# A change to a kernel

A Trainium2 kernel in Tile. Each change is traced through the code before it is run; then its result is given, and at the end why.

## The inputs

From the reference program:

~~~python
D_MODEL = 1024
BATCH = 1
SEQ = 1024
DEPTH = 1
CHUNK = 64
GLA_HEADS = 4
GLA_DK = D_MODEL // 2 // GLA_HEADS
GLA_DV = D_MODEL // GLA_HEADS
GLA_QK = GLA_HEADS * GLA_DK
GLA_V = GLA_HEADS * GLA_DV
GLA_GATE_RANK = 16
GLA_TAU = 16.0
SGU_GROUPS = 4
SGU_BLOCK = 128
SGU_WIDTH = D_MODEL
SGU_DG = SGU_WIDTH // SGU_GROUPS
D_FF = -(-8 * D_MODEL // (3 * 256)) * 256
EPS = 1e-6
IN_SPLITS = (GLA_QK, GLA_QK, GLA_V, GLA_V, GLA_GATE_RANK,
             SGU_WIDTH, SGU_WIDTH, D_MODEL, D_MODEL)
D_IN = int(sum(IN_SPLITS))
IN_OFFSETS = tuple(int(o) for o in np.cumsum(IN_SPLITS)[:-1])
kernel_name = "hybrid_gla_sgu_swiglu_sandwich"
_drawn_inputs = setup_inputs
def setup_inputs(seed: int = 0) -> dict:
    key = jax.random.key(seed)
    ks = jax.random.split(key, 20)
    L = DEPTH
    nrm = jax.random.normal
    def gain(k, shape):
        return 1.0 + 0.05 * nrm(k, shape, jnp.float32)
    return {
        "x": nrm(ks[0], (BATCH, SEQ, D_MODEL), jnp.float32),
        "norm_pre_mix": gain(ks[1], (L, D_MODEL)),
        "w_in": nrm(ks[2], (L, D_MODEL, D_IN), jnp.float32) * D_MODEL ** -0.5,
        "w_gate_up": nrm(ks[3], (L, GLA_GATE_RANK, GLA_QK), jnp.float32) * GLA_GATE_RANK ** -0.5,
        "b_gate": 0.01 * nrm(ks[4], (L, GLA_QK), jnp.float32),
        "gla_norm": gain(ks[5], (L, GLA_HEADS, GLA_DV)),
        "sgu_ln_g": gain(ks[6], (L, SGU_GROUPS, SGU_DG)),
        "sgu_ln_b": 0.02 * nrm(ks[7], (L, SGU_GROUPS, SGU_DG), jnp.float32),
        "w_spatial": nrm(ks[8], (L, SGU_GROUPS, SGU_BLOCK, SGU_BLOCK), jnp.float32) * SGU_BLOCK ** -0.5,
        "b_spatial": 1.0 + 0.02 * nrm(ks[9], (L, SGU_GROUPS, SGU_BLOCK), jnp.float32),
        "w_branch_gla": nrm(ks[10], (L, GLA_V, D_MODEL), jnp.float32) * GLA_V ** -0.5,
        "w_branch_sgu": nrm(ks[11], (L, SGU_WIDTH, D_MODEL), jnp.float32) * SGU_WIDTH ** -0.5,
        "w_out": nrm(ks[12], (L, D_MODEL, D_MODEL), jnp.float32) * D_MODEL ** -0.5,
        "norm_post_mix": gain(ks[13], (L, D_MODEL)),
        "norm_pre_ffn": gain(ks[14], (L, D_MODEL)),
        "w_ffn_in": nrm(ks[15], (L, D_MODEL, 2 * D_FF), jnp.float32) * D_MODEL ** -0.5,
        "w_ffn_out": nrm(ks[16], (L, D_FF, D_MODEL), jnp.float32) * D_FF ** -0.5,
        "norm_post_ffn": gain(ks[17], (L, D_MODEL)),
    }
def setup_inputs(seed=0):
    import zlib
    import numpy as np
    out = dict(_drawn_inputs(seed))
    spreads = {}
    factors = {}
    for name, (base, spread) in spreads.items():
        noise = np.random.default_rng([zlib.crc32(name.encode()), seed]).standard_normal(out[name].shape)
        drawn = base * np.exp(spread * noise) if base else spread * noise
        out[name] = __import__('jax').numpy.asarray(drawn.astype(out[name].dtype))
    for name, factor in factors.items():
        out[name] = (out[name] * factor).astype(out[name].dtype)
    return out
~~~

## The kernel

This version passes the check below. Parts that the changes do not touch are left out, as marked.

~~~python
from contextlib import ExitStack
import concourse.bass as bass
import concourse.tile as tile
from concourse import mybir
from concourse.masks import make_identity
from concourse._compat import with_exitstack
F32 = mybir.dt.float32
F32R = mybir.dt.float32r
AF = mybir.ActivationFunctionType
ALU = mybir.AluOpType
PSUM = bass.MemoryType.PSUM
DRAM = bass.MemoryType.DRAM
P = 128
D = 1024
S = 1024
KT = D // P
NT = S // P
HEADS = 4
DK = 128
DV = 256
DFF = 2816
NF = DFF // P
EPS = 1e-6
OQ, OK, OV, OR, OA, OU, OSV, OG1, OG2 = 0, 512, 1024, 2048, 3072, 3088, 4112, 5136, 6160
@with_exitstack
def hybrid_block(ctx, tc, I, out):
    nc = tc.nc
    x = I["x"][0]
    w_in = I["w_in"][0]
    cst = ctx.enter_context(tc.tile_pool(name="cst", bufs=1))
    pa = ctx.enter_context(tc.tile_pool(name="pa", bufs=14))
    pw = ctx.enter_context(tc.tile_pool(name="pw", bufs=4))
    pr = ctx.enter_context(tc.tile_pool(name="pr", bufs=4))
    pl = ctx.enter_context(tc.tile_pool(name="pl", bufs=2))
    px = ctx.enter_context(tc.tile_pool(name="px", bufs=11))
    py = ctx.enter_context(tc.tile_pool(name="py", bufs=2))
    pst = ctx.enter_context(tc.tile_pool(name="pst", bufs=3))
    pm = ctx.enter_context(tc.tile_pool(name="pm", bufs=8))
    ps = ctx.enter_context(tc.tile_pool(name="ps", bufs=4, space=PSUM))
    pt = ctx.enter_context(tc.tile_pool(name="pt", bufs=4, space=PSUM))
    pd = ctx.enter_context(tc.tile_pool(name="pd", bufs=1, space=DRAM))
    def dram(name, shape):
        return pd.tile(shape, F32, tag=name, name=name)
    kd_d = dram("kd_d", [HEADS, P, S])
    u_d = dram("u_d", [KT, P, S])
    o_d = dram("o_d", [KT, P, S])
    g1_d = dram("g1_d", [KT, P, S])
    g2_d = dram("g2_d", [KT, P, S])
    yg_d = dram("yg_d", [KT, P, S])
    ys_d = dram("ys_d", [KT, P, S])
    m_d = dram("m_d", [KT, P, S])
    x1_d = dram("x1_d", [NT, P, D])
    f_d = dram("f_d", [2, NF, P, 512])
    def big(dt, name):
        return pa.tile([P, 4, 512], dt, tag="A", name=name)
    def slot(name, shape=(P, 1024), dt=F32):
        return px.tile(list(shape), dt, tag="X", name=name)
    def load(name, src, shape=(P, 1024)):
        t = pl.tile(list(shape), F32, tag="L", name=name)
        nc.sync.dma_start(out=t, in_=src)
        return t
    def bank(name):
        return ps.tile([P, 512], F32, tag="mm", name=name)
    def tbank(name):
        return pt.tile([P, 512], F32, tag="tp", name=name)
    def small(name, shape):
        return pm.tile(shape, F32, tag="m", name=name)
    def split(hi, lo, src):
        a = nc.scalar.activation(hi, src, AF.Copy)
        return a, nc.vector.tensor_tensor(out=lo, in0=src, in1=hi, op=ALU.subtract)
    def by4(t):
        return t.rearrange("p (a b) -> p a b", a=4)
    def gain(name):
        return load(f"gain_{name}", I[name][0][None, :].broadcast_to([P, 1024]))
    mhalf = cst.tile([P, 8], F32, name="mhalf")
    nc.gpsimd.memset(mhalf, -0.5)
    ident = cst.tile([P, P], F32, name="ident")
    make_identity(nc, ident)
    def power(rs):
        nc.gpsimd.tensor_tensor(out=rs, in0=rs, in1=mhalf[:, : rs.shape[-1]], op=ALU.pow)
    def rsqrt_mean(ss, n, name):
        rs = small(f"rs_{name}", [P, ss.shape[-1]])
        nc.vector.tensor_scalar(out=rs, in0=ss, scalar1=1.0 / n, scalar2=EPS, op0=ALU.mult, op1=ALU.add)
        power(rs)
        return rs
    def prod3(acc, lh, ll, rh, rl, first, last, onto=False):
        nc.tensor.matmul(acc, lhsT=lh, rhs=rh, start=first, stop=False, skip_group_check=onto)
        nc.tensor.matmul(acc, lhsT=lh, rhs=rl, start=False, stop=False, skip_group_check=onto)
        nc.tensor.matmul(acc, lhsT=ll, rhs=rh, start=False, stop=last, skip_group_check=onto)
    class Background:
        def __init__(self):
            self.tasks = []
        def add(self, gen):
            self.tasks.append(gen)
            return gen
        def step(self, n):
            while n > 0 and self.tasks:
                try:
                    next(self.tasks[0])
                    n -= 1
                except StopIteration:
                    self.tasks.pop(0)
        def need(self, gen):
            while any(t is gen for t in self.tasks):
                self.step(1)
        def drain(self):
            while self.tasks:
                self.step(1)
    bg = Background()
    class Operands:
        def __init__(self, name):
            self.name = name
            self.raw = {}
            self.hl = {}
        def quad(self, r, c):
            if (r, c) not in self.raw:
                self.raw[r, c] = big(F32, f"{self.name}raw{r}{c}")
            return self.raw[r, c]
        def put(self, m, src, cols):
            if m not in self.hl:
                self.hl[m] = (big(F32R, f"{self.name}h{m}"), big(F32R, f"{self.name}l{m}"))
            hi, lo = self.hl[m]
            return split(hi[:, :, cols], lo[:, :, cols], src)
        def tile(self, row, tt):
            r = tt // 4
            cols = slice((tt % 4) * P, (tt % 4) * P + P)
            for c in range(2):
                b = tbank(f"tp_{self.name}{tt}{c}")
                for j in range(4):
                    nc.tensor.transpose(b[:, j * P : (j + 1) * P], row[:, (c * 4 + j) * P : (c * 4 + j + 1) * P], ident)
                nc.scalar.activation(self.quad(r, c)[:, :, cols], by4(b), AF.Copy)
        def sum(self, m, x, y, op, cols, eng):
            t = py.tile([P, 4, P], F32, tag="Y", name=f"{self.name}s{m}")
            eng.tensor_tensor(out=t, in0=x[:, :, cols], in1=y[:, :, cols], op=op)
            self.put(m, t, cols)
        def second(self, tt):
            cols = slice((tt % 4) * P, (tt % 4) * P + P)
            self.put(4, self.raw[1, 1][:, :, cols], cols)
            self.sum(2, self.raw[1, 0], self.raw[1, 1], ALU.add, cols, nc.vector)
        def first(self, tt):
            cols = slice((tt % 4) * P, (tt % 4) * P + P)
            self.after = self.put(3, self.raw[0, 0][:, :, cols], cols)
        def sum5(self, tt):
            cols = slice((tt % 4) * P, (tt % 4) * P + P)
            self.sum(5, self.raw[0, 0], self.raw[0, 1], ALU.add, cols, nc.vector)
        def sum1(self, tt):
            cols = slice((tt % 4) * P, (tt % 4) * P + P)
            self.sum(1, self.raw[0, 0], self.raw[1, 1], ALU.add, cols, nc.vector)
        def rest(self):
            a11, a12, a21, a22 = self.raw[0, 0], self.raw[0, 1], self.raw[1, 0], self.raw[1, 1]
            s7 = [slot(f"{self.name}s7{i}", (P, 2, 512)) for i in range(2)]
            self.last = nc.gpsimd.tensor_tensor(out=a21, in0=a21, in1=a11, op=ALU.subtract)
            for i in range(2):
                two = slice(2 * i, 2 * i + 2)
                nc.vector.tensor_tensor(out=s7[i], in0=a12[:, two], in1=a22[:, two], op=ALU.subtract)
            hi, lo = big(F32R, f"{self.name}h6"), big(F32R, f"{self.name}l6")
            self.hl[6] = (hi, lo)
            for i in range(2):
                two = slice(2 * i, 2 * i + 2)
                split(hi[:, two], lo[:, two], a21[:, two])
            hi, lo = big(F32R, f"{self.name}h7"), big(F32R, f"{self.name}l7")
            self.hl[7] = (hi, lo)
            for i in range(2):
                two = slice(2 * i, 2 * i + 2)
                split(hi[:, two], lo[:, two], s7[i])
            self.raw = {}
    ORDER = (4, 2, 3, 5, 1, 6, 7)
    class Pair:
        def __init__(self, name, W, c0, c1, done):
            self.name, self.W, self.c0, self.c1, self.done = name, W, c0, c1, done
            self.w = {}
            self.raw = None
            self.park = {}
            self.out = [None, None]
        def fetch(self):
            self.raw = []
            for k in range(2):
                t = pr.tile([P, 4, 256], F32, tag="raw", name=f"raw_{self.name}{k}")
                rows = self.W[k * 512 : (k + 1) * 512, :].rearrange("(k p) c -> p k c", p=P)
                if self.c1 == self.c0 + P:
                    nc.sync.dma_start(out=t, in_=rows[:, :, self.c0 : self.c0 + 256])
                else:
                    nc.sync.dma_start(out=t[:, :, 0:P], in_=rows[:, :, self.c0 : self.c0 + P])
                    nc.sync.dma_start(out=t[:, :, P:256], in_=rows[:, :, self.c1 : self.c1 + P])
                self.raw.append(t)
        def prepare(self, m, early):
            a, b = self.raw
            w11, w12, w21, w22 = a[:, :, 0:P], a[:, :, P:256], b[:, :, 0:P], b[:, :, P:256]
            ops = {2: (w11,), 5: (w22,), 4: (w21, w11, ALU.subtract), 3: (w12, w22, ALU.subtract),
                   1: (w11, w22, ALU.add), 6: (w11, w12, ALU.add), 7: (w21, w22, ALU.add)}[m]
            src = ops[0]
            if len(ops) == 3:
                src = py.tile([P, 4, P], F32, tag="Y", name=f"wsum_{self.name}{m}")
                eng = nc.gpsimd if early else nc.vector
                eng.tensor_tensor(out=src, in0=ops[0], in1=ops[1], op=ops[2])
            w = pw.tile([P, 2, 4, P], F32R, tag="w", name=f"w_{self.name}{m}")
            split(w[:, 0], w[:, 1], src)
            self.w[m] = w
        def product(self, m, A):
            hi, lo = A.hl[m]
            w = self.w.pop(m)
            base = {6: 3, 7: 1}.get(m)
            acc = self.park[base, "bank"] if base else bank(f"{self.name}_m{m}")
            for k in range(4):
                prod3(acc, w[:, 0, k], w[:, 1, k], hi[:, k], lo[:, k], base is None and k == 0, k == 3, base is not None)
            self.collect(m, acc)
        def collect(self, m, acc):
            pk = self.park
            T1, T2 = slice(0, 512), slice(512, 1024)
            def emit(col, half, in0, in1):
                if self.out[col] is None:
                    self.out[col] = slot(f"{self.name}_o{col}")
                o = self.out[col][:, T2 if half else T1]
                nc.vector.tensor_tensor(out=o, in0=in0, in1=in1, op=ALU.add)
                self.done(self, col, half, o)
# ... lines 216 to 237 left out
    LEAD = 2
# ... lines 239 to 258 left out
        def fetch(self, n):
            while self.fetched < min(n, len(self.order)):
                self.order[self.fetched].fetch()
                self.fetched += 1
        def prepare(self, n):
            while self.ready < min(n, len(self.todo)):
                p, m = self.todo[self.ready]
                self.fetch(self.order.index(p) + 1)
                p.prepare(m, self.ready < self.hold)
                self.ready += 1
        def run(self, n=None, fill=0):
            end = len(self.todo) if n is None else min(len(self.todo), self.at + n)
            while self.at < end:
                p, m = self.todo[self.at]
                self.prepare(self.at + 1 + LEAD)
                if self.at >= self.hold:
                    self.fetch(self.order.index(p) + 2)
                p.product(m, self.A)
                self.at += 1
                bg.step(fill)
    ones = cst.tile([P, 1], F32, name="ones")
    nc.vector.memset(ones, 1.0)
    zero = cst.tile([P, 1], F32, name="zero")
    nc.vector.memset(zero, 0.0)
    later = cst.tile([P, P], F32, name="later")
# ... lines 284 to 288 left out
    laterr = cst.tile([P, P], F32R, name="laterr")
    nc.vector.tensor_copy(laterr, later)
    chunks = cst.tile([P, 2], F32, name="chunks")
# ... lines 292 to 294 left out
    chunksr = cst.tile([P, 2], F32R, name="chunksr")
    nc.vector.tensor_copy(chunksr, chunks)
    decay = cst.tile([P, HEADS, NT * 2], F32, name="decay")
    vecs = cst.tile([P, 24], F32, name="vecs")
    ln_g, ln_b, gn = vecs[:, 0:8], vecs[:, 8:16], vecs[:, 16:24]
    A = Operands("a")
    def norm_tile(tt):
        xt = xts[tt]
        a = slot(f"a_{tt}")
        ss = small(f"ss_{tt}", [P, 1])
        nc.scalar.activation(a, xt, AF.Square, accum_out=ss)
        rs = rsqrt_mean(ss, D, f"a{tt}")
        nc.vector.scalar_tensor_tensor(out=a, in0=xt, scalar=rs, in1=g_pre, op0=ALU.mult, op1=ALU.mult)
        A.tile(a, tt)
    def store(dst, t):
        nc.gpsimd.dma_start(out=dst, in_=t)
    def to_dram(func, dst, base):
        def done(p, col, half, o):
            nc.scalar.activation(o, o, func)
            if (col, half) in ((0, 0), (1, 1)):
                store(dst[base + col], p.out[col])
        return done
    heads = [dict() for _ in range(HEADS)]
    groups = [dict() for _ in range(4)]
    def kq_done(h):
        def done(p, col, half, o):
            if col == 1:
                nc.scalar.activation(o, o, AF.Copy, scale=DK ** -0.5)
            if (col, half) == (0, 0):
                heads[h]["k"], heads[h]["q"] = p.out
                heads[h]["kt"] = bg.add(k_rows(h))
        return done
    def v_done(h):
        def done(p, col, half, o):
            if (col, half) == (0, 0):
                heads[h]["vT"] = p.out
                heads[h]["scan"] = bg.add(scan(h))
        return done
    def r_done(h):
        def done(p, col, half, o):
            nc.scalar.activation(o, o, AF.Silu)
            if (col, half) in ((0, 0), (1, 1)):
                bg.need(heads[h]["scan"])
                t = load(f"ot_{h}{col}", o_d[h * 2 + col])
                nc.vector.tensor_tensor(out=t, in0=t, in1=p.out[col], op=ALU.mult)
                store(yg_d[h * 2 + col], t)
        return done
    def sv_done(g):
        def done(p, col, half, o):
            nc.scalar.activation(o, o, AF.Gelu_apprx_tanh)
            if (col, half) == (0, 0):
                groups[g]["vT"] = p.out
                bg.add(spatial(g))
        return done
# ... lines 349 to 369 left out
        for half in range(2):
# ... lines 371 to 437 left out
    def scan(h):
# ... lines 439 to 442 left out
        def rows(half):
            v[half] = slot(f"v_{h}{half}", (P, 4, DV))
            for q in range(2):
                b = tbank(f"vt_{h}{half}{q}")
                for j in range(2):
                    tt = half * 4 + q * 2 + j
                    for c in range(2):
                        nc.tensor.transpose(b[:, (j * 2 + c) * P : (j * 2 + c + 1) * P],
                                            hd["vT"][c][:, tt * P : (tt + 1) * P], ident)
                nc.scalar.activation(v[half][:, q * 2 : q * 2 + 2, :], b.rearrange("p (a b) -> p a b", a=2), AF.Copy)
                yield
        def update(tt):
            ubs = [tbank(f"u_{h}{tt}{c}") for c in range(2)]
            for j in range(2):
                for c in range(2):
                    part = slice(c * 64, c * 64 + 64)
                    nc.tensor.matmul(ubs[c][:, j * DV : (j + 1) * DV],
                                     lhsT=hd["kk"][part, (tt + j) * P : (tt + j + 1) * P],
                                     rhs=v[(tt + j) // 4][part, (tt + j) % 4, :], start=True, stop=True)
            return ubs
        for half in range(2):
            yield from rows(half)
        on = None
        for tt in range(NT):
# ... lines 467 to 470 left out
            for c in range(2):
                st = pst.tile([P, DV], F32, tag="st", name=f"st_{h}{tt}{c}")
# ... lines 473 to 513 left out
    def mixer_constants():
# ... lines 515 to 518 left out
        wT = cst.tile([P, 4, P], F32, name="wT")
        groups[0]["wT"] = wT
        b = tbank("wspT")
        for g in range(4):
            nc.tensor.transpose(b[:, g * P : (g + 1) * P], wsp[:, g], ident)
        nc.vector.tensor_copy(wT, by4(b))
        nc.vector.memset(wT[64:128, :, 0:64], 0.0)
        yield
        allone = slot("allone", (P, P))
        nc.vector.memset(allone, 1.0)
        rb = tbank("rowsum")
        nc.tensor.matmul(rb, lhsT=allone, rhs=wT.rearrange("p a b -> p (a b)"), start=True, stop=True)
        bsp = slot("bsp", (P, 4, P))
        nc.sync.dma_start(out=bsp, in_=I["b_spatial"][0:1].broadcast_to([P, 4, P]))
        bias = slot("bias", (P, 8, P))
        groups[0]["bias"] = bias
        for ct in range(8):
            g = ct // 2
            nc.vector.scalar_tensor_tensor(out=bias[:, ct], in0=rb[:, g * P : (g + 1) * P],
                                           scalar=ln_b[:, ct : ct + 1], in1=bsp[:, g], op0=ALU.mult, op1=ALU.add)
        yield
    def spatial(g):
        vT = groups[g]["vT"]
        wT, bias = groups[0]["wT"], groups[0]["bias"]
        vns = []
        for half in range(2):
            vn = slot(f"vn_{g}{half}", (P, 4, DV))
            for q in range(2):
                b = tbank(f"st_{g}{half}{q}")
                for j in range(2):
                    tt = half * 4 + q * 2 + j
                    for c in range(2):
                        nc.tensor.transpose(b[:, (j * 2 + c) * P : (j * 2 + c + 1) * P],
                                            vT[c][:, tt * P : (tt + 1) * P], ident)
                mv = small(f"mv_{g}{half}{q}", [P, 2, 2])
                bs = small(f"bs_{g}{half}{q}", [P, 2, 6])
                for j in range(2):
                    nc.vector.bn_stats(out=bs[:, j], in_=b[:, j * DV : (j + 1) * DV])
                    nc.vector.bn_aggr(out=mv[:, j], in_=bs[:, j])
                rs = small(f"rsv_{g}{half}{q}", [P, 2])
                nc.vector.tensor_scalar(out=rs, in0=mv[:, :, 1], scalar1=EPS, scalar2=None, op0=ALU.add)
                power(rs)
                for j in range(2):
                    nc.vector.tensor_scalar(out=vn[:, q * 2 + j], in0=b[:, j * DV : (j + 1) * DV],
                                            scalar1=mv[:, j, 0:1], scalar2=rs[:, j : j + 1], op0=ALU.subtract,
                                            op1=ALU.mult)
                yield
            vns.append(vn)
        yield
        yield
        for half in range(2):
            vn = vns[half]
            ut = load(f"ut_{g}{half}", u_d[g * 2 : g * 2 + 2, :, half * 512 : half * 512 + 512].rearrange("k p t -> p k t"),
                      (P, 2, 512))
            y = slot(f"ys_{g}{half}", (P, 2, 512))
            for c in range(2):
                ct = g * 2 + c
                mb = tbank(f"mx_{g}{half}{c}")
                for j in range(4):
                    nc.tensor.matmul(mb[:, j * P : (j + 1) * P], lhsT=vn[:, j, c * P : (c + 1) * P], rhs=wT[:, g],
                                     start=True, stop=True)
                nc.vector.scalar_tensor_tensor(out=by4(y[:, c]), in0=by4(mb), scalar=ln_g[:, ct : ct + 1],
                                               in1=bias[:, ct : ct + 1, :].broadcast_to([P, 4, P]), op0=ALU.mult,
                                               op1=ALU.add)
                yield
            nc.vector.tensor_tensor(out=y, in0=y, in1=ut, op=ALU.mult)
            store(ys_d[g * 2 : g * 2 + 2, :, half * 512 : half * 512 + 512].rearrange("k p t -> p k t"), y)
    def pair(kind, i):
        off, dst, func = {"su": (OU, u_d, AF.Gelu_apprx_tanh), "g1": (OG1, g1_d, AF.Sigmoid),
                          "g2": (OG2, g2_d, AF.Sigmoid), "v": (OV, None, None), "r": (OR, None, None),
                          "sv": (OSV, None, None), "kq": (OK, None, None)}[kind]
        done = {"kq": kq_done, "v": v_done, "r": r_done, "sv": sv_done}
        d = done[kind](i) if kind in done else to_dram(func, dst, i * 2)
        if kind == "kq":
            return Pair(f"kq{i}", w_in, OK + i * P, OQ + i * P, d)
        return Pair(f"{kind}{i}", w_in, off + i * 256, off + i * 256 + P, d)
    plan = [("su", 0), ("su", 1), ("kq", 0), ("v", 0), ("kq", 1), ("v", 1), ("su", 2), ("kq", 2), ("v", 2), ("su", 3),
            ("kq", 3), ("v", 3), ("g1", 0), ("r", 0), ("sv", 0), ("g1", 1), ("r", 1), ("sv", 1), ("g1", 2), ("r", 2),
            ("sv", 2), ("g1", 3), ("r", 3), ("sv", 3), ("g2", 0), ("g2", 1), ("g2", 2), ("g2", 3)]
    stream = Stream([pair(k, i) for k, i in plan], A, True)
    xts = {}
    with tc.manual_schedule(engines={mybir.EngineType.SP}):
        g_row = slot("g_row", (1, D))
        nc.sync.dma_start(out=g_row, in_=I["norm_pre_mix"][0:1, :])
        for q in (2, 3, 0, 1):
            xx = pa.tile([P, 2, D], F32, tag="A", name=f"xx_{q}")
            for i in range(2):
                tt = q * 2 + i
                nc.sync.dma_start(out=xx[:, i], in_=x[tt * P : (tt + 1) * P, :])
                xts[tt] = xx[:, i]
                if tt == 7:
# ... lines 610 to 615 left out
    for j in range(2):
        b = tbank(f"gb_{j}")
        nc.tensor.matmul(b, lhsT=one_row, rhs=g_row[:, j * 512 : j * 512 + 512], start=True, stop=True)
        nc.vector.tensor_copy(g_pre[:, j * 512 : j * 512 + 512], b)
    for tt in (4, 5, 6, 7, 0, 1, 2, 3):
        norm_tile(tt)
        if tt > 3:
            A.second(tt)
        else:
            A.first(tt)
        if tt == 5:
# ... lines 627 to 632 left out
    for tt in (0, 1, 2, 3):
        A.sum5(tt)
    stream.run(1)
    for tt in (0, 1, 2, 3):
# ... lines 637 to 639 left out
    stream.run(6)
    heads[0]["decays"] = bg.add(decays(*low_rank()))
    stream.run(70, 2)
    bg.add(mixer_constants())
    stream.run(None, 2)
    bg.drain()
    def weights(W, c0, tag):
        ws = []
        for i in range(2):
            raw = pr.tile([P, 4, 256], F32, tag="raw", name=f"raw_{tag}{i}")
            nc.sync.dma_start(out=raw, in_=W[i * 512 : (i + 1) * 512, c0 : c0 + 256].rearrange("(k p) c -> p k c", p=P))
            for j in range(2):
                w = pw.tile([P, 2, 2, 256], F32R, tag="w", name=f"w_{tag}{i}{j}")
                split(w[:, 0], w[:, 1], raw[:, 2 * j : 2 * j + 2])
                ws.append(w)
        return ws
    def col_tile(A, ws, c, half, name):
        acc = bank(name)
        cols = slice(c * P, c * P + P)
        for kt in range(KT):
            hi, lo = A[kt // 4][half]
            w = ws[kt // 2]
            prod3(acc, w[:, 0, kt % 2, cols], w[:, 1, kt % 2, cols], hi[:, kt % 4, :], lo[:, kt % 4, :],
                  kt == 0, kt == KT - 1)
        return acc
    def load_quads(src, name, halves):
        A = [[None, None], [None, None]]
        for half in halves:
            for q in range(2):
                hi, lo = big(F32R, f"{name}h{q}{half}"), big(F32R, f"{name}l{q}{half}")
                A[q][half] = (hi, lo)
                for i in range(2):
                    k0 = q * 4 + i * 2
                    t = load(f"{name}r{q}{half}{i}",
                             src[k0 : k0 + 2, :, half * 512 : half * 512 + 512].rearrange("k p t -> p k t"), (P, 2, 512))
                    split(hi[:, i * 2 : i * 2 + 2], lo[:, i * 2 : i * 2 + 2], t)
        return A
    ysT = load_quads(ys_d, "ys", (0, 1))
    wb = I["w_branch_sgu"][0]
    for j in range(4):
        w = weights(wb, j * 256, f"bs{j}")
        for c in range(2):
            ct = j * 2 + c
            gt = slot(f"g2t_{ct}")
            nc.sync.dma_start(out=gt, in_=g2_d[ct])
            for half in range(2):
                acc = col_tile(ysT, w, c, half, f"bs_{ct}{half}")
                cols = slice(half * 512, half * 512 + 512)
                nc.vector.tensor_tensor(out=gt[:, cols], in0=acc, in1=gt[:, cols], op=ALU.mult)
            store(m_d[ct], gt)
    ygT = load_quads(yg_d, "yg", (1, 0))
    wb = I["w_branch_gla"][0]
    mT = [[None, None], [None, None]]
    for j in range(4):
        w = weights(wb, j * 256, f"bg{j}")
        for half in (1, 0):
            if j % 2 == 0:
                mT[j // 2][half] = (big(F32R, f"mh{j}{half}"), big(F32R, f"ml{j}{half}"))
            hi, lo = mT[j // 2][half]
            for c in range(2):
                ct = j * 2 + c
                acc = col_tile(ygT, w, c, half, f"bg_{ct}{half}")
                gt = slot(f"g1t_{ct}{half}", (P, 2, 512))
                cols = slice(half * 512, half * 512 + 512)
                nc.sync.dma_start(out=gt[:, 0], in_=g1_d[ct, :, cols])
                nc.sync.dma_start(out=gt[:, 1], in_=m_d[ct, :, cols])
                m = py.tile([P, 512], F32, tag="Y", name=f"m_{ct}{half}")
                nc.vector.tensor_tensor(out=m, in0=acc, in1=gt[:, 0], op=ALU.mult)
                nc.vector.tensor_tensor(out=m, in0=m, in1=gt[:, 1], op=ALU.add)
                split(hi[:, ct % 4], lo[:, ct % 4], m)
    def wide_weights(W, rows, j, tag, pools):
        ws = []
        for i in range(0, len(rows), 2):
            raw = pr.tile([P, 2, 512], F32, tag="raw", name=f"raw_{tag}{i}")
            r0 = rows[i] * P
            nc.sync.dma_start(out=raw, in_=W[r0 : r0 + 2 * P, j * 512 : (j + 1) * 512].rearrange("(k p) c -> p k c", p=P))
            for k in range(2):
                pool, tg = pools(rows[i + k])
                w = pool.tile([P, 2, 512], F32R, tag=tg, name=f"w_{tag}{i + k}")
                split(w[:, 0], w[:, 1], raw[:, k])
                ws.append(w)
        return ws
    def scaled_half(mix, ss, acc, j, g):
        cols = slice(j * 512, j * 512 + 512)
        junk = py.tile([P, 512], F32, tag="Y", name="junk")
        nc.scalar.activation(junk, acc, AF.Square, accum_out=ss[:, j : j + 1])
        nc.vector.tensor_tensor(out=mix[:, cols], in0=acc, in1=g[:, cols], op=ALU.mult)
    def both(ss, name):
        nc.vector.tensor_tensor(out=ss[:, 2:3], in0=ss[:, 0:1], in1=ss[:, 1:2], op=ALU.add)
        return rsqrt_mean(ss[:, 2:3], D, name)
    def gain_slot(name):
        t = slot(f"gain_{name}")
        nc.sync.dma_start(out=t, in_=I[name][0:1, :].broadcast_to([P, D]))
        return t
    g_pm = gain_slot("norm_post_mix")
    g_pf = gain_slot("norm_pre_ffn")
    Hs = Operands("h")
    wf = I["w_ffn_in"][0]
    fpend = {}
    def f_done(i):
        def done(p, col, half, o):
            if col == 0 and half == 1 and i < 2:
                with tc.issue_after(Hs.after[0].ins):
                    nc.scalar.activation(o, o, AF.Silu)
            elif col == 0:
                nc.scalar.activation(o, o, AF.Silu)
            if half in fpend.setdefault(i, {}):
                a, b = p.out[0], p.out[1]
                cols = slice(half * 512, half * 512 + 512)
                nc.vector.tensor_tensor(out=a[:, cols], in0=a[:, cols], in1=b[:, cols], op=ALU.mult)
                store(f_d[half, i], a[:, cols])
            fpend[i][half] = True
        return done
    fstream = Stream([Pair(f"f{i}", wf, i * P, DFF + i * P, f_done(i)) for i in range(NF)], Hs, True)
    mixes = {}
    wo = I["w_out"][0]
    late = []
    for half, j, fin in ((1, 0, False), (1, 1, True), (0, 1, False), (0, 0, True)):
        w = wide_weights(wo, list(range(KT)), j, f"wo{half}{j}", lambda k: (pw, "w") if k < 4 else (px, "X"))
        for tt in range(half * 4, half * 4 + 4):
            acc = bank(f"wo_{tt}{j}")
            c = slice((tt % 4) * P, (tt % 4) * P + P)
            for kt in range(KT):
                hi, lo = mT[kt // 4][half]
                prod3(acc, hi[:, kt % 4, c], lo[:, kt % 4, c], w[kt][:, 0], w[kt][:, 1], kt == 0, kt == KT - 1)
                if kt == 3 and len(late) >= (2 if fin else 1):
                    late.pop(0)()
            if not fin:
                mixes[tt] = (slot(f"mix_{tt}"), small(f"ssm_{tt}", [P, 4]))
            if tt == 3 and fin:
                fstream.prepare(2)
            mix, ss = mixes[tt]
            scaled_half(mix, ss, acc, j, g_pm)
            if fin:
                xt = load(f"xr_{tt}", x[tt * P : (tt + 1) * P, :])
                rs = both(ss, f"pm{tt}")
                nc.vector.scalar_tensor_tensor(out=xt, in0=mix, scalar=rs, in1=xt, op0=ALU.mult, op1=ALU.add)
                store(x1_d[tt], xt)
                nc.scalar.activation(mix, xt, AF.Square, accum_out=ss[:, 3:4])
                rs = rsqrt_mean(ss[:, 3:4], D, f"pf{tt}")
                nc.vector.scalar_tensor_tensor(out=mix, in0=xt, scalar=rs, in1=g_pf, op0=ALU.mult, op1=ALU.mult)
                def after(mix=mix, tt=tt):
                    Hs.tile(mix, tt)
                    if tt > 3:
                        Hs.second(tt)
                    else:
                        Hs.first(tt)
                late.append(after)
    late.pop(0)()
    late.pop(0)()
    fstream.run(3)
    fstream.prepare(6)
    for tt in range(4):
        Hs.sum5(tt)
    fstream.run(2)
    for tt in range(4):
        Hs.sum1(tt)
    fstream.run(1)
    Hs.rest()
    fstream.run()
    g_po = gain_slot("norm_post_ffn")
    w2 = I["w_ffn_out"][0]
    HOLD = 6
    mixes = {}
    def load_f(half):
        fT = []
        for f0 in range(0, NF, 4):
            n = min(4, NF - f0)
            hi, lo = big(F32R, f"fh{half}{f0}"), big(F32R, f"fl{half}{f0}")
            for i in range(0, n, 2):
                t = load(f"fr{half}{f0}{i}", f_d[half, f0 + i : f0 + i + 2].rearrange("k p t -> p k t"), (P, 2, 512))
                split(hi[:, i : i + 2], lo[:, i : i + 2], t)
            fT.append((hi, lo))
        return fT
    fT = load_f(1)
    for half, j, fin in ((1, 0, False), (1, 1, True), (0, 1, False), (0, 0, True)):
        w = []
        accs = [bank(f"fo_{half}{j}{t}") for t in range(4)]
        def fmul(f, t):
            hi, lo = fT[f // 4]
            prod3(accs[t], hi[:, f % 4, t * P : (t + 1) * P], lo[:, f % 4, t * P : (t + 1) * P], w[f][:, 0],
                  w[f][:, 1], f == 0, f == NF - 1)
        last = half == 0 and fin
        cut = NF - HOLD if last else NF - 2
        for f in range(0, NF, 2):
            w += wide_weights(w2, [f, f + 1], j, f"w2{half}{j}{f}", lambda k: (px, "X") if last and k >= cut else (pw, "w"))
            if f < cut:
                for ff in (f, f + 1):
                    for t in range(4):
                        fmul(ff, t)
        now = fT
        if last:
            xlast = pa.tile([P, 2, D], F32, tag="A", name="xlast")
        if fin and half == 1:
            nxt = load_f(0)
        for t in range(4):
            tt = half * 4 + t
            fT = now
            for f in range(cut, NF):
                fmul(f, t)
            if not fin:
                mixes[tt] = (slot(f"y_{tt}"), small(f"ssy_{tt}", [P, 3]))
            mix, ss = mixes[tt]
            scaled_half(mix, ss, accs[t], j, g_po)
            if fin:
                if half == 1 or t > 1:
                    xt = xlast[:, t - 2] if last else slot(f"x1_{tt}")
                    nc.sync.dma_start(out=xt, in_=x1_d[tt])
                else:
                    xt = load(f"x1_{tt}", x1_d[tt])
                rs = both(ss, f"po{tt}")
                for q in (1, 0):
                    cols = slice(q * 512, q * 512 + 512)
                    nc.vector.scalar_tensor_tensor(out=xt[:, cols], in0=mix[:, cols], scalar=rs, in1=xt[:, cols],
                                                   op0=ALU.mult, op1=ALU.add)
                    if last:
                        nc.sync.dma_start(out=out[0, tt * P : (tt + 1) * P, cols], in_=xt[:, cols])
                if not last:
                    store(out[0, tt * P : (tt + 1) * P, :], xt)
        if fin and half == 1:
            fT = nxt
_INS = ["x", "norm_pre_mix", "w_in", "w_gate_up", "b_gate", "gla_norm", "sgu_ln_g", "sgu_ln_b", "w_spatial",
        "b_spatial", "w_branch_gla", "w_branch_sgu", "w_out", "norm_post_mix", "norm_pre_ffn", "w_ffn_in",
        "w_ffn_out", "norm_post_ffn"]
def kernel(**inputs):
    import numpy as np
    import concourse.bacc as bacc
    from concourse.bass_utils import run_bass_kernel_spmd as run
    nc = bacc.Bacc("TRN2", target_bir_lowering=False, num_devices=1)
    arrays, I = {}, {}
    for n in _INS:
        a = np.ascontiguousarray(inputs[n])
        arrays[f"in_{n}"] = a
        I[n] = nc.dram_tensor(f"in_{n}", a.shape, mybir.dt.from_np(a.dtype), kind="ExternalInput").ap()
    out = nc.dram_tensor("out_0", (1, S, D), F32, kind="ExternalOutput").ap()
    with tile.TileContext(nc, schedule_with_timeline_sim=True) as tc:
        hybrid_block(tc, I, out)
    r = run(nc, [arrays], core_ids=[0])
    return r.results[0]["out_0"]
~~~

## The check

Each version is built for the chip and then run in the instruction-level simulator with its race detector on. The run must end, and the outputs must be finite and agree with the reference within bounds. A version can fail by a data race, a semaphore race, a deadlock, NaN or inf, wrong values, a read of memory that it has not written, or a refusal by the build. The simulator fills memory that was never written with NaN and refuses most reads of bytes that still belong to an earlier tile. Tile gives a tile its slot at its first write; tiles of one tag take their slots in the order in which the code first writes them, while other ready work may be reordered; a deadlock over slots is found when the kernel is built. The race detector takes semaphore waits and drains, with what follows from them, as order. Queue order serves between TensorE's matmuls and transposes, except in the row-tile case below; on another engine it does not order a compute instruction's write after an earlier compute instruction's read, whatever the distance. It also counts as data races, when nothing orders them, two engines on one PSUM bank and 32-partition quadrant, reads included; two matmuls from different row tiles of one tiling mode into one bank and quadrant; and two Pool instructions in which different Q7 cores both read or both write the same 16 partitions, the cores being counted from each operand's start partition. A wait on an engine's compute instruction covers its earlier compute instructions. Most reads of SBUF or PSUM bytes last written under another tensor's name are refused, padding included.

## Change 1, to the kernel above

~~~diff
--- before.py
+++ after.py
@@ -50,7 +50,8 @@
     ys_d = dram("ys_d", [KT, P, S])
     m_d = dram("m_d", [KT, P, S])
     x1_d = dram("x1_d", [NT, P, D])
-    f_d = dram("f_d", [2, NF, P, 512])
+    fs_d = dram("fs_d", [7, NF // 2, P, 512])
+    ws_d = dram("ws_d", [5, NF // 2, P, 512])
     def big(dt, name):
         return pa.tile([P, 4, 512], dt, tag="A", name=name)
     def slot(name, shape=(P, 1024), dt=F32):
@@ -674,6 +675,29 @@
                              src[k0 : k0 + 2, :, half * 512 : half * 512 + 512].rearrange("k p t -> p k t"), (P, 2, 512))
                     split(hi[:, i * 2 : i * 2 + 2], lo[:, i * 2 : i * 2 + 2], t)
         return A
+    w2 = I["w_ffn_out"][0]
+    NK = NF // 2
+    WSUM = {6: 0, 7: 1, 4: 2, 3: 3, 1: 4}
+    def output_sums(k):
+        r1, r2 = slot(f"w2a_{k}"), slot(f"w2b_{k}")
+        nc.sync.dma_start(out=r1, in_=w2[k * P : (k + 1) * P, :])
+        nc.sync.dma_start(out=r2, in_=w2[(NK + k) * P : (NK + k + 1) * P, :])
+        L, R = slice(0, 512), slice(512, 1024)
+        two = lambda i: ws_d[i : i + 2, k].rearrange("i p c -> p i c")
+        t = slot(f"w2s_{k}", (P, 2, 512))
+        nc.gpsimd.tensor_tensor(out=t[:, 0], in0=r1[:, L], in1=r1[:, R], op=ALU.add)
+        nc.gpsimd.tensor_tensor(out=t[:, 1], in0=r2[:, L], in1=r2[:, R], op=ALU.add)
+        store(two(0), t)
+        yield
+        t = slot(f"w2t_{k}", (P, 2, 512))
+        nc.gpsimd.tensor_tensor(out=t[:, 0], in0=r2[:, L], in1=r1[:, L], op=ALU.subtract)
+        nc.gpsimd.tensor_tensor(out=t[:, 1], in0=r1[:, R], in1=r2[:, R], op=ALU.subtract)
+        store(two(2), t)
+        nc.gpsimd.tensor_tensor(out=r1[:, L], in0=r1[:, L], in1=r2[:, R], op=ALU.add)
+        store(ws_d[4, k], r1[:, L])
+        yield
+    for k in range(NK):
+        bg.add(output_sums(k))
     ysT = load_quads(ys_d, "ys", (0, 1))
     wb = I["w_branch_sgu"][0]
     for j in range(4):
@@ -687,6 +711,7 @@
                 cols = slice(half * 512, half * 512 + 512)
                 nc.vector.tensor_tensor(out=gt[:, cols], in0=acc, in1=gt[:, cols], op=ALU.mult)
             store(m_d[ct], gt)
+            bg.step(1)
     ygT = load_quads(yg_d, "yg", (1, 0))
     wb = I["w_branch_gla"][0]
     mT = [[None, None], [None, None]]
@@ -707,6 +732,8 @@
                 nc.vector.tensor_tensor(out=m, in0=acc, in1=gt[:, 0], op=ALU.mult)
                 nc.vector.tensor_tensor(out=m, in0=m, in1=gt[:, 1], op=ALU.add)
                 split(hi[:, ct % 4], lo[:, ct % 4], m)
+                bg.step(1)
+    bg.drain()
     def wide_weights(W, rows, j, tag, pools):
         ws = []
         for i in range(0, len(rows), 2):
@@ -735,22 +762,43 @@
     g_pf = gain_slot("norm_pre_ffn")
     Hs = Operands("h")
     wf = I["w_ffn_in"][0]
-    fpend = {}
+    FSUM = {5: 0, 2: 1, 1: 2, 7: 3, 6: 4, 3: 5, 4: 6}
+    T1, T2 = slice(0, 512), slice(512, 1024)
+    fdone = {}
     def f_done(i):
         def done(p, col, half, o):
-            if col == 0 and half == 1 and i < 2:
+            if col == 0 and half == 1 and i % NK == 0:
                 with tc.issue_after(Hs.after[0].ins):
                     nc.scalar.activation(o, o, AF.Silu)
             elif col == 0:
                 nc.scalar.activation(o, o, AF.Silu)
-            if half in fpend.setdefault(i, {}):
-                a, b = p.out[0], p.out[1]
-                cols = slice(half * 512, half * 512 + 512)
-                nc.vector.tensor_tensor(out=a[:, cols], in0=a[:, cols], in1=b[:, cols], op=ALU.mult)
-                store(f_d[half, i], a[:, cols])
-            fpend[i][half] = True
+            if (col, half) not in ((1, 1), (0, 0)):
+                return
+            f, b = p.out
+            cols = slice(half * 512, half * 512 + 512)
+            nc.vector.tensor_tensor(out=f[:, cols], in0=f[:, cols], in1=b[:, cols], op=ALU.mult)
+            if half == 1:
+                return
+            k = i % NK
+            fdone[i] = f
+            if i < NK:
+                t = slot(f"f6_{k}", (P, 512))
+                nc.gpsimd.tensor_tensor(out=t, in0=f[:, T2], in1=f[:, T1], op=ALU.subtract)
+                store(fs_d[4, k], t)
+                store(fs_d[5, k], f[:, T1])
+                return
+            e = fdone.pop(k)
+            two = lambda i: fs_d[i : i + 2, k].rearrange("i p t -> p i t")
+            t = slot(f"f52_{k}")
+            nc.gpsimd.tensor_tensor(out=t, in0=e, in1=f, op=ALU.add)
+            store(two(0), t.rearrange("p (i t) -> p i t", i=2))
+            store(fs_d[6, k], f[:, T2])
+            t = slot(f"f17_{k}", (P, 2, 512))
+            nc.gpsimd.tensor_tensor(out=t[:, 0], in0=e[:, T1], in1=f[:, T2], op=ALU.add)
+            nc.gpsimd.tensor_tensor(out=t[:, 1], in0=f[:, T1], in1=f[:, T2], op=ALU.subtract)
+            store(two(2), t)
         return done
-    fstream = Stream([Pair(f"f{i}", wf, i * P, DFF + i * P, f_done(i)) for i in range(NF)], Hs, True)
+    fstream = Stream([Pair(f"f{i}", wf, i * P, DFF + i * P, f_done(i)) for k in range(NK) for i in (k, NK + k)], Hs, True)
     mixes = {}
     wo = I["w_out"][0]
     late = []
@@ -798,66 +846,96 @@
     Hs.rest()
     fstream.run()
     g_po = gain_slot("norm_post_ffn")
-    w2 = I["w_ffn_out"][0]
-    HOLD = 6
-    mixes = {}
-    def load_f(half):
-        fT = []
-        for f0 in range(0, NF, 4):
-            n = min(4, NF - f0)
-            hi, lo = big(F32R, f"fh{half}{f0}"), big(F32R, f"fl{half}{f0}")
-            for i in range(0, n, 2):
-                t = load(f"fr{half}{f0}{i}", f_d[half, f0 + i : f0 + i + 2].rearrange("k p t -> p k t"), (P, 2, 512))
-                split(hi[:, i : i + 2], lo[:, i : i + 2], t)
-            fT.append((hi, lo))
-        return fT
-    fT = load_f(1)
-    for half, j, fin in ((1, 0, False), (1, 1, True), (0, 1, False), (0, 0, True)):
-        w = []
-        accs = [bank(f"fo_{half}{j}{t}") for t in range(4)]
-        def fmul(f, t):
-            hi, lo = fT[f // 4]
-            prod3(accs[t], hi[:, f % 4, t * P : (t + 1) * P], lo[:, f % 4, t * P : (t + 1) * P], w[f][:, 0],
-                  w[f][:, 1], f == 0, f == NF - 1)
-        last = half == 0 and fin
-        cut = NF - HOLD if last else NF - 2
-        for f in range(0, NF, 2):
-            w += wide_weights(w2, [f, f + 1], j, f"w2{half}{j}{f}", lambda k: (px, "X") if last and k >= cut else (pw, "w"))
-            if f < cut:
-                for ff in (f, f + 1):
+    HOLD = 5
+    SETS = {2: tbank, 4: bank, 3: tbank, 1: bank, 5: tbank, 7: tbank}
+    def operands(m, k0, n):
+        ra = load(f"fa{m}{k0}", fs_d[FSUM[m], k0 : k0 + n].rearrange("k p t -> p k t"), (P, n, 512))
+        rw = pr.tile([P, n, 512], F32, tag="raw", name=f"fw{m}{k0}")
+        if m in WSUM:
+            src = ws_d[WSUM[m], k0 : k0 + n].rearrange("k p c -> p k c")
+        else:
+            r, c = ((k0, 0), (NK + k0, 512))[m == 5]
+            src = w2[r * P : (r + n) * P, c : c + 512].rearrange("(k p) c -> p k c", p=P)
+        nc.sync.dma_start(out=rw, in_=src)
+        ops = []
+        for t, nm in ((ra, "a"), (rw, "w")):
+            o = pa.tile([P, 2, n, 512], F32R, tag="A", name=f"f{nm}s{m}{k0}")
+            split(o[:, 0], o[:, 1], t)
+            ops.append(o)
+        return ops
+    C, ssy, accs = {}, {}, {}
+    ssys = cst.tile([P, NT, 3], F32, name="ssys")
+    def quad(r, c):
+        C[r, c] = big(F32, f"c{r}{c}")
+        return C[r, c]
+    def part(r, c, t):
+        q = C[r, c][:, t]
+        ssy[r, t] = ssys[:, r * 4 + t]
+        junk = py.tile([P, 512], F32, tag="Y", name="junk")
+        nc.scalar.activation(junk, q, AF.Square, accum_out=ssy[r, t][:, c : c + 1])
+        nc.vector.tensor_tensor(out=q, in0=q, in1=g_po[:, c * 512 : c * 512 + 512], op=ALU.mult)
+    def final(r, t):
+        tt = r * 4 + t
+        xt = slot(f"x1_{tt}")
+        nc.sync.dma_start(out=xt, in_=x1_d[tt])
+        rs = both(ssy[r, t], f"po{tt}")
+        for c in (1, 0):
+            cols = slice(c * 512, c * 512 + 512)
+            nc.vector.scalar_tensor_tensor(out=xt[:, cols], in0=C[r, c][:, t], scalar=rs, in1=xt[:, cols], op0=ALU.mult,
+                                           op1=ALU.add)
+            if r == 0:
+                nc.sync.dma_start(out=out[0, tt * P : (tt + 1) * P, cols], in_=xt[:, cols])
+        if r == 1:
+            store(out[0, tt * P : (tt + 1) * P, :], xt)
+    def gather(m, t):
+        acc = accs[m][t]
+        tt = nc.vector.tensor_tensor
+        if m == 2:
+            nc.scalar.activation(C[1, 1][:, t], acc, AF.Copy)
+        elif m == 4:
+            nc.scalar.activation(C[0, 0][:, t], acc, AF.Copy)
+            tt(out=C[1, 0][:, t], in0=acc, in1=C[1, 1][:, t], op=ALU.add)
+            part(1, 0, t)
+        elif m == 3:
+            nc.scalar.activation(C[0, 1][:, t], acc, AF.Copy)
+            tt(out=C[1, 1][:, t], in0=acc, in1=C[1, 1][:, t], op=ALU.subtract)
+        elif m == 1:
+            tt(out=C[0, 0][:, t], in0=acc, in1=C[0, 0][:, t], op=ALU.add)
+        elif m == 5:
+            tt(out=C[0, 0][:, t], in0=C[0, 0][:, t], in1=acc, op=ALU.subtract)
+            tt(out=C[0, 1][:, t], in0=acc, in1=C[0, 1][:, t], op=ALU.add)
+            part(0, 1, t)
+        elif m == 6:
+            tt(out=C[1, 1][:, t], in0=acc, in1=C[1, 1][:, t], op=ALU.add)
+            part(1, 1, t)
+            final(1, t)
+        else:
+            tt(out=C[0, 0][:, t], in0=acc, in1=C[0, 0][:, t], op=ALU.add)
+            part(0, 0, t)
+            final(0, t)
+    for m in (2, 4, 3, 1, 5, 6, 7):
+        onto = m == 6
+        accs[m] = accs[1] if onto else [SETS[m](f"fo_{m}{t}") for t in range(4)]
+        for q in {2: ((1, 1),), 4: ((0, 0), (1, 0)), 3: ((0, 1),)}.get(m, ()):
+            quad(*q)
+        held = {}
+        def fmul(k, t):
+            a, w, j = held[k]
+            prod3(accs[m][t], a[:, 0, j, t * P : (t + 1) * P], a[:, 1, j, t * P : (t + 1) * P], w[:, 0, j], w[:, 1, j],
+                  k == 0 and not onto, k == NK - 1, onto)
+        cut = NK - HOLD if m == 7 else NK - 1
+        for k0 in range(0, NK, 2):
+            n = min(2, NK - k0)
+            a, w = operands(m, k0, n)
+            for j in range(n):
+                held[k0 + j] = (a, w, j)
+                if k0 + j < cut:
                     for t in range(4):
-                        fmul(ff, t)
-        now = fT
-        if last:
-            xlast = pa.tile([P, 2, D], F32, tag="A", name="xlast")
-        if fin and half == 1:
-            nxt = load_f(0)
+                        fmul(k0 + j, t)
         for t in range(4):
-            tt = half * 4 + t
-            fT = now
-            for f in range(cut, NF):
-                fmul(f, t)
-            if not fin:
-                mixes[tt] = (slot(f"y_{tt}"), small(f"ssy_{tt}", [P, 3]))
-            mix, ss = mixes[tt]
-            scaled_half(mix, ss, accs[t], j, g_po)
-            if fin:
-                if half == 1 or t > 1:
-                    xt = xlast[:, t - 2] if last else slot(f"x1_{tt}")
-                    nc.sync.dma_start(out=xt, in_=x1_d[tt])
-                else:
-                    xt = load(f"x1_{tt}", x1_d[tt])
-                rs = both(ss, f"po{tt}")
-                for q in (1, 0):
-                    cols = slice(q * 512, q * 512 + 512)
-                    nc.vector.scalar_tensor_tensor(out=xt[:, cols], in0=mix[:, cols], scalar=rs, in1=xt[:, cols],
-                                                   op0=ALU.mult, op1=ALU.add)
-                    if last:
-                        nc.sync.dma_start(out=out[0, tt * P : (tt + 1) * P, cols], in_=xt[:, cols])
-                if not last:
-                    store(out[0, tt * P : (tt + 1) * P, :], xt)
-        if fin and half == 1:
-            fT = nxt
+            for k in range(cut, NK):
+                fmul(k, t)
+            gather(m, t)
 _INS = ["x", "norm_pre_mix", "w_in", "w_gate_up", "b_gate", "gla_norm", "sgu_ln_g", "sgu_ln_b", "w_spatial",
         "b_spatial", "w_branch_gla", "w_branch_sgu", "w_out", "norm_post_mix", "norm_pre_ffn", "w_ffn_in",
         "w_ffn_out", "norm_post_ffn"]
~~~

### Trace

1. Hunks in order.
- DRAM pool: `f_d` goes; `fs_d` [7,11,128,512] and `ws_d` [5,11,128,512] come.
- `output_sums(k)`: tag X slots, Pool adds, stores to `ws_d`; 11 background tasks. `w2` moves up.
- `bg.step(1)` in the two branch loops, then `bg.drain()`.
- `f_done`: products kept in SBUF, Pool sums, stores to `fs_d`; pairs reordered 0, 11, 1, 12 and so on.
- Output stage: seven products. Tags A, raw, L, X, Y, mm, tp, m; new `ssys` in `cst`.

2. Do the background steps finish before `ws_d` is read? Each task yields twice, so 22 steps. `step` pops a finished generator without spending n. The first loop makes 8 steps, the second 4*2*2 = 16, then comes `bg.drain()`. Earlier tasks were already drained. All five `ws_d` rows for k = 0..10 are written.

3. Are the weight sums right? With r1 = (w11, w12) and r2 = (w21, w22), row 0 is w11+w12, row 1 w21+w22, row 2 w21-w11, row 3 w12-w22, row 4 w11+w22. `WSUM` maps 6, 7, 4, 3, 1 to them, matching the table in `Pair.prepare`. Row 4 is formed in place in `r1[:, L]` after every other reader of that half. This is a Pool write after Pool reads, which queue order alone does not cover. All are accesses to a Tile tile, whose WAR dependencies Tile records and synchronises. All operands start at partition 0, so Q7 cores match. Pool touches only SBUF here.

4. X slots in this phase: r1, r2, one or two sums, and gt tiles, out of 11. At k = 0 the live set is about five. No slot cycle.

5. Does `f_done` multiply finished halves? With ORDER 4,2,3,5,1,6,7, block (col 0, half 1) = M2+M4 is complete by product 2, (1,0) = M3+M5 by product 5's turn, (1,1) needs M6 and (0,0) needs M7. `collect` is partly left out, but `to_dram` stores a whole column 0 at (0,0) and a whole column 1 at (1,1), agreeing with that order. So at (1,1) the T2 half of `f` has had Silu, and at (0,0) T1 has both factors.

6. Does `fdone.pop(k)` find its entry? Pair k precedes NK+k. For the first two pairs the interleaving is in the left-out `Stream.__init__`. The printed list puts pair 0 before pair 11. An opposite completion would be a Python KeyError, but nothing printed suggests it. The condition `i % NK == 0` picks 0 and 11, the same first two positions as the former `i < 2`, and `Hs.after` is set by the last `late` call before `fstream.run(3)`.

7. F sums: i < 11 gives T1 = A11, T2 = A21; i >= 11 gives A12, A22. Row 4 = A21-A11 (m 6), row 5 = A11 (m 3), rows 0 and 1 = A11+A12 and A21+A22 (m 5, 2), row 6 = A22 (m 4), row 2 = A11+A22 (m 1), row 3 = A12-A22 (m 7). `FSUM` agrees. k = 0, 5, 10 are all written, so no unwritten DRAM row. The lambda captures the current k and is called at once.

8. X pressure in the stream: is one extra `e` too much? At the end of pair 11 the live ones are e, f, b, f52, f17, with `f6` draining and the gain slots dying after the norms. The opening pairs hold four outputs, two `s7` tiles and parked values. The parking lines are in `collect`, left out. The printed part stays below 11, and `e` occupies the slot its pair already had. No printed cycle.

9. Output operands. `rw` [P,2,512] is 4 KiB, equal to `raw`; `ra` 4 KiB fits L; `o` [P,2,2,512] is 8 KiB, equal to `big`. At k0 = 10, n = 1 halves them. For m = 2 the source is w2 rows k0, column 0 (w11); for m = 5 rows 11+k0, column 512 (w22). Matmul: lhsT [128,128], rhs [128,512], one bank.

10. A slots. `quad` calls `big` before the operands, but the first write is in `gather`, so the slot comes after them. Worst case is m = 7: cut = 6, blocks 6, 8, 10 held, two tiles each = 6, plus the C tiles (0,0) and (0,1) = 8 of 14. Former tenants are the `Hs` pairs, released by the last stream products. No cycle. Raw and L buffers are freed by `split` without any matmul.

11. PSUM. m 2 takes four tp, m 4 four mm, m 3 tp, m 1 mm, m 5 tp, m 6 continues on m 1's mm, m 7 tp. Each reuse waits for gathers of two products before, which depend on nothing later. For m 4, ScalarE and VectorE both read one bank; Tile serialises same-bank accesses of two engines.

12. Does m 6 really add? `k == 0 and not onto` gives start False, and the group check is skipped. The Trainium skill (PSUM) says a matmul without first_mm adds where the bit is set, and that VectorE reads or writes never change bits. m 1 set all 512 columns on 128 partitions, each accumulator owns its bank, and `accs[1]` lives until m 6, so nothing clears them. Result is M1+M6. The DVE read for m 1 precedes the m 6 write by a tracked WAR.

13. Gather algebra: C11 slot (1,1): M2, then M3-M2, then M1+M6+M3-M2. (1,0): M4+M2. (0,0): M4, +M1, -M5, +M7. (0,1): M3, then M5+M3. All four match the block product. `part` scales C by gain only after its last addition: (1,0) at 4, (0,1) at 5, (1,1) at 6, (0,0) at 7. Nothing reads (1,0) or (0,1) raw afterwards.

14. Statistics: `part` fills column c of `ssys[:, r*4+t]`; `both` adds 0 and 1 into 2. Row 1: c = 0 at m 4, c = 1 at m 6, then `final(1, t)`. Row 0: c = 1 at m 5, c = 0 at m 7, then `final(0, t)`. Written before read. DVE ops take one PSUM input each.

15. Space: `ssys` adds 8*3*4 = 96 bytes. Pools: 112+16+16+8+44+4+3 = 203 KiB = 207872 bytes. Printed `cst` tiles: 32+512+32+32+512+512+32+32+256+96+2048 = 4096 bytes. `pm`, at [P,2,6] padded to 64, is 512. With `ssys` this is 212576 against roughly 212992. Left-out lines may hold more tiles, so the full total cannot be formed; the growth is only 96 bytes. A small refusal risk stays open.

16. Final: x1 rows are read from `x1_d` under its own name, into fresh X slots; both output halves and all eight tt are stored. `g_po` is loaded before.

17. Weighing: no fault followed. The riskiest new access is m 6 accumulating on the banks of m 1 after a DVE read, closed by `accs[m] = accs[1] if onto` with start False and own banks. Remaining doubts are the tight SBUF space and the hidden stream order. The forecast is a pass.

Verdict before the run: it passes the check (chance of passing: 85 in 100).

### Result

The version passed the check.

## Why change 1 passed

A near version deadlocked:

~~~text
DeadlockException: Deadlock detected!
Tile rs_po4_12585 (needed by I-12586, InstTensorScalarPtr from kernel.py::84) is waiting for a slot of tag 'm' of pool 'pm' (bufs=8); all of that tag's slots are held by ssy_00_12364, ssy_01_12373, ssy_02_12382, ssy_03_12391, ssy_10_11739, ssy_11_11748, ssy_12_11757, ssy_13_11766.
If the tiles on a line above must be live at the same time, raise bufs= for their tag or give some of them another tag.
  line 953, in kernel: with tile.TileContext(nc, schedule_with_timeline_sim=True) as tc:
~~~

From that version to this one:

~~~diff
--- before.py
+++ after.py
@@ -865,4 +865,5 @@
         return ops
     C, ssy, accs = {}, {}, {}
+    ssys = cst.tile([P, NT, 3], F32, name="ssys")
     def quad(r, c):
         C[r, c] = big(F32, f"c{r}{c}")
@@ -870,6 +871,5 @@
     def part(r, c, t):
         q = C[r, c][:, t]
-        if (r, t) not in ssy:
-            ssy[r, t] = small(f"ssy_{r}{t}", [P, 3])
+        ssy[r, t] = ssys[:, r * 4 + t]
         junk = py.tile([P, 512], F32, tag="Y", name="junk")
         nc.scalar.activation(junk, q, AF.Square, accum_out=ssy[r, t][:, c : c + 1])
~~~

The version could most easily have broken in the statistics of the output stage. `part(1, 0, t)` runs at m = 4 and `part(0, 1, t)` at m = 5, while `final(1, t)` comes only at m = 6 and `final(0, t)` at m = 7. So eight statistics are live when the first `both` asks `rsqrt_mean` for another small tile.

In the near version each came from `small(f"ssy_{r}{t}", [P, 3])`, tag `m` of pool `pm`, bufs=8. The message shows ssy_00 to ssy_03 and ssy_10 to ssy_13 holding all eight slots while rs_po4 waits. rs_po4 is needed for `final(1, 0)`. The row 0 statistics cannot be released before m = 7, and ssy_10 is still to be read through that very `rs`. It is a ninth live tile for eight slots.

`ssys = cst.tile([P, NT, 3], F32, name="ssys")` with `ssy[r, t] = ssys[:, r * 4 + t]` takes the eight out of the tag, so `pm` serves only the short-lived `rs` tiles in this stage. The cost is 96 bytes per partition. The deciding rule, that all live tiles of one tag must fit its bufs, comes from the message. Tile found that deadlock while building, so no program reached a chip.

The trace in hindsight. The forecast was right, but no step counted the slots of tag `m`. Step 14 checked only the order and values of the statistics, and step 15 only the bytes of `ssys` and `pm`; the reason for `ssys` was missed.

Step 8 is false in "`e` occupies the slot its pair already had": `fdone[i] = f` keeps that tile through the whole of pair NK+k, where the old code let it go after its own stores, so one more X slot is live.

Recounted and right: 16 steps in step 2, 8 of 14 A tiles in step 10, and 212576 bytes in step 15.

Steps 5, 6 and 8 leaned on the left-out `collect` or `Stream.__init__`. The pass settles their doubts about stream order and X slots, and the space doubt of step 15, for the build and simulator.

To carry over. When a reordered computation keeps partial statistics open across several products, count the live tiles of their tag at the first request for one more, small tiles included, and not only the large tiles and the bytes.
